# A change to a kernel

A Trainium2 kernel in Tile for eight cores. Each change is traced through the code before it is run; then its result is given, and at the end why.

## The inputs

From the reference program:

~~~python
D_MODEL = 2048
BATCH = 1
SEQ = 256
DEPTH = 1
N_META = 16
HEAD_DIM = 128
FOX_HEADS = 8
SB_HEADS = 8
FOX_WIDTH = FOX_HEADS * HEAD_DIM
SB_WIDTH = SB_HEADS * HEAD_DIM
D_FF = 5632
Q_BLOCK = 128
RMS_EPS = 1e-6
FFN_RESIDUAL_WEIGHT = 0.5
FORGET_BIAS_INIT = 3.0
IN_SIZES = [FOX_WIDTH, FOX_WIDTH, FOX_WIDTH, FOX_HEADS,
            SB_WIDTH, SB_WIDTH, SB_WIDTH,
            D_MODEL, D_MODEL]
IN_PROJ_WIDTH = sum(IN_SIZES)
IN_SPLIT_POINTS = [int(v) for v in np.cumsum(IN_SIZES)[:-1]]
kernel_name = "hybrid_fox_stickbreak_macaron"
_drawn_inputs = setup_float32
def setup_float32(seed: int = 0) -> dict:
    key = jax.random.key(0)
    ks = jax.random.split(key, 20)
    f32 = jnp.float32
    nrm = lambda k, shape, fan_in: jax.random.normal(k, shape, f32) * (fan_in ** -0.5)
    gain = lambda k, shape: 1.0 + 0.02 * jax.random.normal(k, shape, f32)
    return {
        "x": jax.random.normal(ks[0], (BATCH, SEQ, D_MODEL), f32),
        "meta_tokens": jax.random.normal(ks[1], (N_META, D_MODEL), f32),
        "ffn1_norm": gain(ks[2], (DEPTH, D_MODEL)),
        "ffn1_w_gate": nrm(ks[3], (DEPTH, D_MODEL, D_FF), D_MODEL),
        "ffn1_w_up": nrm(ks[4], (DEPTH, D_MODEL, D_FF), D_MODEL),
        "ffn1_w_down": nrm(ks[5], (DEPTH, D_FF, D_MODEL), D_FF),
        "mix_norm": gain(ks[6], (DEPTH, D_MODEL)),
        "w_in": nrm(ks[7], (DEPTH, D_MODEL, IN_PROJ_WIDTH), D_MODEL),
        "b_forget": FORGET_BIAS_INIT + 0.1 * jax.random.normal(ks[8], (DEPTH, FOX_HEADS), f32),
        "fox_q_norm": gain(ks[9], (DEPTH, FOX_HEADS, HEAD_DIM)),
        "fox_k_norm": gain(ks[10], (DEPTH, FOX_HEADS, HEAD_DIM)),
        "w_branch_fox": nrm(ks[11], (DEPTH, FOX_WIDTH, D_MODEL), FOX_WIDTH),
        "w_branch_sb": nrm(ks[12], (DEPTH, SB_WIDTH, D_MODEL), SB_WIDTH),
        "w_out": nrm(ks[13], (DEPTH, D_MODEL, D_MODEL), D_MODEL),
        "ffn2_norm": gain(ks[14], (DEPTH, D_MODEL)),
        "ffn2_w_gate": nrm(ks[15], (DEPTH, D_MODEL, D_FF), D_MODEL),
        "ffn2_w_up": nrm(ks[16], (DEPTH, D_MODEL, D_FF), D_MODEL),
        "ffn2_w_down": nrm(ks[17], (DEPTH, D_FF, D_MODEL), D_FF),
    }
def setup_float32(seed=0):
    import zlib
    import numpy as np
    out = dict(_drawn_inputs(seed))
    spreads = {}
    factors = {'ffn1_norm': 6.221,
     'mix_norm': 5.869,
     'b_forget': 19.374,
     'fox_q_norm': 8.0,
     'fox_k_norm': 8.0,
     'ffn2_norm': 7.493}
    for name, (base, spread) in spreads.items():
        noise = np.random.default_rng([zlib.crc32(name.encode()), seed]).standard_normal(out[name].shape)
        drawn = base * np.exp(spread * noise) if base else spread * noise
        out[name] = __import__('jax').numpy.asarray(drawn.astype(out[name].dtype))
    for name, factor in factors.items():
        out[name] = (out[name] * factor).astype(out[name].dtype)
    return out
def setup_inputs():
    return {k: jnp.asarray(v).astype(jnp.bfloat16) for k, v in setup_float32(0).items()}
~~~

## The kernel

This version passes the check below. Parts that the changes do not touch are left out, as marked.

~~~python
# ... lines 1 to 3 stand in the diff
BF = mybir.dt.bfloat16
F32 = mybir.dt.float32
I32 = mybir.dt.int32
ACT = mybir.ActivationFunctionType
OP = mybir.AluOpType
AX = mybir.AxisListType
ALL = ("core_a", "core_b", "hbm")
EPS = 1e-6
L = 272
NEG = -1.0e30
SCALE = 128 ** -0.5
def input_shard_spec():
    d2 = (None, None, ALL)
    d1 = (None, ALL)
    return {
# ... lines 19 to 31 stand in the diff
            shared[name] = sp.tile(shape, BF, name=name)
            return shared[name]
        ha = sh("ha", [128, 8, 2 * L])
        hb = sh("hb", [128, 8, 2 * L])
        hc = sh("hc", [128, 8, L])
        hd = sh("hd", [128, 4, L])
        hA = sh("hA", [128, 8, L])
        hB = sh("hB", [128, 8, L])
        oA = sh("oA", [128, 8, 256])
        oB = sh("oB", [128, 8, 256])
        xg = sh("xg", [128, 16, L])
        pr1 = sp.tile([128, 8, 3], F32, name="pr1")
        pr2 = sp.tile([128, 8, 2], F32, name="pr2")
# ... lines 45 to 52 stand in the diff
    def t(shape, dt, name, tag=None, bufs=None):
        kw = {}
        if tag:
            kw["tag"] = tag
        if bufs:
            kw["bufs"] = bufs
        return sp.tile(shape, dt, name=name, **kw)
    cnt = [0]
    def bank(dt=F32):
        cnt[0] += 1
        return pp.tile([128, 512 if dt == F32 else 1024], dt, name=f"pb{cnt[0]}", tag="bank")
    loads = []
    def load(dst, src, depth=4):
        i = nc.sync.dma_start(out=dst, in_=src)
        if len(loads) >= depth:
            tc.add_manual_dep(i.ins, loads[-depth].ins.name,
                              mybir.DependencyInfo(mybir.DependencyClass.Sync, mybir.DependencyReason.DATA),
                              reason="bound the loads in flight")
        loads.append(i)
        return i
    def bcast(dst, src, pat, sizes=None):
        s = sems.pop(0)
        kw = {"sizes": sizes} if sizes else {}
        inc = cc.remote_dma_broadcast_einops(dst, src, remote_sem=s, repeat=pat, **kw)
        return lambda: cc.wait_inc(s, inc, acquire=[dst])
    x = ins["x"]
    xv = x[0, :, :].rearrange("(t p) f -> p t f", p=128)
    xt = t([128, 2, 2048], BF, "xt", "x8")
    xm = t([32, 2048], BF, "xm", "w4")
    nc.sync.dma_start(out=xm[0:16, :], in_=ins["meta_tokens"][:, :])
# ... lines 83 to 89 stand in the diff
        w1.append([w[:, k, :, :] for k in range(4)])
    w1 = [k for c in w1 for k in c]
    ident = t([128, 128], BF, "ident")
# ... lines 93 to 100 stand in the diff
    V.memset(onesf[:], 1.0)
    V.memset(onesb[:], 1.0)
    G.memset(mfox[:], 0.0)
    G.affine_select(out=mfox[:], in_=mfox[:], compare_op=OP.is_ge, fill=NEG, base=0, pattern=[[-1, 128]], channel_multiplier=1)
    G.memset(msb[:], 0.0)
    G.affine_select(out=msb[:], in_=msb[:], compare_op=OP.is_gt, fill=NEG, base=0, pattern=[[-1, 128]], channel_multiplier=1)
    def gu1_load(p):
        w1 = []
        for c in range(2):
            w = t([128, 8, 2, 256], BF, f"{p}w1{c}", f"wqk{c}")
            for h in range(2):
                for s, nm in enumerate((f"{p}_w_gate", f"{p}_w_up")):
                    r0 = c * 1024 + h * 512
                    load(w[:, 4 * h:4 * h + 4, s, :], ins[nm][0, r0:r0 + 512, 0:256].rearrange("(k p) n -> p k n", p=128))
            w1 += [w[:, k, :, :] for k in range(8)]
        return w1
    def gu2_load(p, between=lambda: None):
        w2 = []
        for c in range(4):
            w = t([128, 4, 960], BF, f"{p}w2{c}", f"w2{c}")
            for h in range(2):
                for s, nm in enumerate((f"{p}_w_gate", f"{p}_w_up")):
                    r0 = c * 512 + h * 256
                    load(w[:, 2 * h:2 * h + 2, s * 512:s * 512 + 448], ins[nm][0, r0:r0 + 256, 256:704].rearrange("(k p) n -> p k n", p=128))
            w2.append(w)
            if c == 0:
                between()
        return w2
# ... lines 129 to 134 stand in the diff
            G.dma_start(out=d[r * 16:(r + 1) * 16, :, :], in_=wr[r, 640:704, :].rearrange("(c p) n -> p c n", p=16))
    def down_load(p):
        w = ins[f"{p}_w_down"][0, :, :].rearrange("(r q) n -> q r n", q=704)
        tiles = []
        for j in range(5):
            d = t([128, 8, 256], BF, f"{p}wd{j}", f"wd{j}")
            for h in range(2):
                load(d[:, 4 * h:4 * h + 4, :], w[j * 128:(j + 1) * 128, 4 * h:4 * h + 4, :])
            tiles.append(d)
        d = t([128, 4, 256], BF, f"{p}wdr", "wdr")
        tiles.append(d)
        return tiles
# ... lines 147 to 164 stand in the diff
        P.transpose(pm[:, 18 * k:18 * k + 17], xm[0:17, k * 128:(k + 1) * 128], ident[0:17, 0:17])
    pmv = pm[:, 0:288].rearrange("p (k c) -> p k c", c=18)
    S1 = t([128, 4], F32, "S1")
    V.memset(S1[:], 1.0)
    A.activation(oB[0:16, :, :].rearrange("p r f -> p (r f)"), xm[0:16, :], ACT.Square, accum_out=S1[0:16, 2:3])
    g1 = t([128, 16], F32, "g1")
    V.tensor_copy(g1[:], pmv[:, :, 16])
    V.tensor_tensor(xg[:, :, 0:16], pmv[:, :, 0:16], g1[:].rearrange("p (k a) -> p k a", a=1).broadcast_to([128, 16, 16]), op=OP.mult)
    S1c = t([128, 2, 4], F32, "S1c")
    junk = oA[:].rearrange("p r f -> p (r f)")
    def xpose(q):
        px = [bank(BF), bank(BF)]
        for k in range(4):
            for tt in range(2):
                P.transpose(px[k % 2][:, k // 2 * 256 + tt * 128:k // 2 * 256 + tt * 128 + 128], xt[:, tt, (q * 4 + k) * 128:(q * 4 + k + 1) * 128], ident[:])
        for k in range(4):
            kk = q * 4 + k
            src = px[k % 2][:, k // 2 * 256:k // 2 * 256 + 256]
            if k % 2 == 0:
                V.tensor_scalar(xg[:, kk, 16:L], src, g1[:, kk:kk + 1], None, op0=OP.mult)
            else:
                A.activation(xg[:, kk, 16:L], src, ACT.Copy, scale=g1[:, kk:kk + 1])
    def xsquare(q):
        for tt in range(2):
            A.activation(junk[:, 0:512], xt[:, tt, q * 512:(q + 1) * 512], ACT.Square, accum_out=S1c[:, tt, q:q + 1])
    def rsqrt(dst, src, n, name, pre=None):
        xe = t([128, n], F32, name + "xe", "nrxe%d" % n)
        ti = t([128, n], I32, name + "ti", "nrti%d" % n)
        t1 = t([128, n], F32, name + "t1", "nrt1%d" % n)
        if pre is not None:
            V.tensor_scalar(xe[:], src, pre, EPS, op0=OP.mult, op1=OP.add)
            src = xe[:]
        V.tensor_scalar(ti[:], src.bitcast(I32), 1, None, op0=OP.logical_shift_right)
        V.tensor_scalar(dst.bitcast(I32), ti[:], -1.0, float(0x5F3759DF), op0=OP.mult, op1=OP.add)
        for _ in range(2):
            V.tensor_tensor(t1[:], dst, dst, op=OP.mult)
# ... lines 201 to 216 stand in the diff
            if places:
                A.copy(rb[:, off:off + n], dst)
        if not places:
            A.copy(rb[:], ps[:, 0:width])
        return rb
    own = [t([128, 2, L], BF, "own0"), t([128, 2, L], BF, "own1"), t([128, L], BF, "own2"), t([64, L], BF, "own3")]
    def glu(dst, pg, pu, rbg, rbu, np_, n, name):
        tg = t([128, L], F32, name + "tg", "tg", bufs=2)
        vu = t([128, L], F32, name + "vu", "vu", bufs=2)
        V.tensor_tensor(tg[0:np_, 0:n], pg, rbg, op=OP.mult)
        A.activation(tg[0:np_, 0:n], tg[0:np_, 0:n], ACT.Silu)
        V.tensor_tensor(vu[0:np_, 0:n], pu, rbu, op=OP.mult)
        V.tensor_tensor(dst, tg[0:np_, 0:n], vu[0:np_, 0:n], op=OP.mult)
    def ffn_gu(p, w1, w2, wd, pass1, rhs, n, get_rb):
        b1 = [bank() for _ in range(4)]
        def step1(k, off, wd, ap):
            for j in range(2):
                for s in range(2):
                    P.matmul(b1[2 * j + s][:, off:off + wd], lhsT=w1[k][:, s, j * 128:(j + 1) * 128], rhs=ap, start=k == 0, stop=k == 15)
        pass1(step1)
        b2 = [bank() for _ in range(4)]
        rb = None
        for k in range(16):
            for j in range(2):
                for s in range(2):
                    P.matmul(b2[2 * j + s][:, 0:n], lhsT=w2[k // 4][:, k % 4, s * 512 + j * 128:s * 512 + (j + 1) * 128], rhs=rhs(k), start=k == 0, stop=k == 15)
            if k == 5:
                rb = get_rb([b[:, 272:512] for b in b1])
                for j in range(2):
                    glu(own[0][:, j, 0:n], b1[2 * j][:, 0:n], b1[2 * j + 1][:, 0:n], rb[:, 0:n], rb[:, 0:n], 128, n, f"{p}a{j}")
        w_a = bcast(ha[:, :, 0:2 * n].rearrange("p r (j f) -> p r j f", j=2), own[0][:, :, 0:n], "R p j f -> S p R j f")
        rest_load(p, wd[5])
        pair_up(w2)
        for j in range(2):
            glu(own[1][:, j, 0:n], b2[2 * j][:, 0:n], b2[2 * j + 1][:, 0:n], rb[:, 0:n], rb[:, 0:n], 128, n, f"{p}b{j}")
        w_b = bcast(hb[:, :, 0:2 * n].rearrange("p r (j f) -> p r j f", j=2), own[1][:, :, 0:n], "R p j f -> S p R j f")
        w_a()
        b3 = [bank() for _ in range(3)]
        for k in range(16):
            P.matmul(b3[2][:, 0:n], lhsT=w2[k // 4][:, k % 4, 384:512], rhs=rhs(k), start=k == 0, stop=k == 15)
        glu(own[3][:, 0:n], b3[2][0:64, 0:n], b3[2][64:128, 0:n], rb[0:64, 0:n], rb[64:128, 0:n], 64, n, f"{p}d")
        w_d = bcast(hd[:, :, 0:n], own[3][:, 0:n], "R (c p) f -> S (R p) c f", {"p": 16})
        for i in range(2):
            for k in range(16):
                P.matmul(b3[i][:, 0:n], lhsT=w2[k // 4][:, k % 4, 256 + 512 * i:384 + 512 * i], rhs=rhs(k), start=k == 0, stop=k == 15)
        w_b()
        glu(own[2][:, 0:n], b3[0][:, 0:n], b3[1][:, 0:n], rb[:, 0:n], rb[:, 0:n], 128, n, f"{p}c")
        w_c = bcast(hc[:, :, 0:n], own[2][:, 0:n], "R p f -> S p R f")
        w_d()
        w_c()
    def hid_tiles(n):
        out = []
        for h, base in ((ha, 0), (hb, 2)):
            for j in range(2):
                for r in range(8):
                    out.append((base + j, r, h[:, r, j * n:(j + 1) * n]))
        for c in range(4):
            out.append((5, c, hd[:, c, 0:n]))
        for r in range(8):
            out.append((4, r, hc[:, r, 0:n]))
        return out
    r1 = t([128, 4], F32, "r1")
    d1 = []
    def ffn1_pass1(step):
# ... lines 281 to 283 left out
        for q in range(4):
            for k in range(4):
                step(q * 4 + k, 0, L, xg[:, q * 4 + k, :])
            if q < 2:
                xpose(q + 2)
                xsquare(q + 1)
        xsquare(3)
        V.tensor_reduce(S1[:, 0:2], S1c[:], axis=AX.X, op=OP.add)
        rsqrt(r1[:, 0:3], S1[:, 0:3], 3, "n1", pre=1.0 / 2048)
# ... lines 293 to 304 stand in the diff
        for tt in range(2):
            P.transpose(pr[:, m * 272 + 16 + tt * 128:m * 272 + 144 + tt * 128], xo[:, tt, m * 128:(m + 1) * 128], ident[:])
    xres = t([128, 2, L], F32, "xres", "xres")
    xresg = t([128, 2, L], F32, "xresg", "hg")
# ... lines 309 to 321 stand in the diff
                load(wgt[m][i][:, 4 * h:4 * h + 4, :], wi[:, m, 4 * h:4 * h + 4, bass.ds(pid * 256 + o, 256)])
    wbr = [t([128, 8, 256], BF, f"wbr{i}", ("w4", "w4b")[i]) for i in range(2)]
    for i, nm in enumerate(("w_branch_fox", "w_branch_sb")):
        v = ins[nm][0, :, :].rearrange("(r p) n -> p r n", p=128)
        for h in range(2):
            load(wbr[i][:, 4 * h:4 * h + 4, :], v[:, 4 * h:4 * h + 4, :])
    wo = t([128, 16, 256], BF, "wo", "x8")
    for h in range(4):
        load(wo[:, 4 * h:4 * h + 4, :], ins["w_out"][0, h * 512:(h + 1) * 512, :].rearrange("(k p) n -> p k n", p=128))
# ... lines 331 to 333 left out
    h1res = t([128, 2, L], F32, "h1res")
    sqh = t([128, 2, L], BF, "sqh", "sqh")
    HT = hid_tiles(L)
    w_h = []
    pds = [bank(), bank()]
    def down1(m, lo, hi):
        for i in range(lo, hi):
            wt, r, ap = HT[i]
            P.matmul(pds[m][:, 0:L], lhsT=wd1[wt][:, r, m * 128:(m + 1) * 128], rhs=ap, start=i == 0, stop=i == 43)
# ... lines 343 to 345 left out
    for m in range(2):
        pd = pds[m]
        if m == 1:
            down1(1, 20, 44)
        V.scalar_tensor_tensor(hs[:, m, :], pd[:, 0:L], gq[:, m:m + 1], xresg[:, m, :], op0=OP.mult, op1=OP.add)
        w_h.append(bcast((hA, hB)[m][:], hs[:, m, :], "R p f -> S p R f"))
        V.scalar_tensor_tensor(h1res[:, m, :], pd[:, 0:L], 0.5, xres[:, m, :], op0=OP.mult, op1=OP.add)
        A.activation(sqh[:, m, :], h1res[:, m, :], ACT.Square)
        if m == 1:
# ... lines 355 to 393 stand in the diff
    for m in range(2):
        G.tensor_scalar(h1g[:, m, :], h1res[:, m, :], sm[:, 2 + m:3 + m], None, op0=OP.mult)
    ssum = t([128, 4], F32, "ssum")
    ms2 = t([128, 4], F32, "ms2")
    r2 = t([128, 4], F32, "r2")
    V.tensor_reduce(ssum[:, 0:3], pr1[:].rearrange("p r c -> p c r"), axis=AX.X, op=OP.add)
# ... lines 400 to 559 stand in the diff
        pb = [bank(), bank()]
# ... lines 561 to 573 stand in the diff
        w()
    h2res = t([128, 2, 256], F32, "h2res", "tgt")
    xgf = xg[:].rearrange("p a b -> p (a b)")
    h2 = [xgf[:, i * 2048:(i + 1) * 2048].rearrange("p (r j f) -> p r j f", r=8, j=2) for i in range(2)]
    h2both = xgf[:, 0:4096].rearrange("p (h r j f) -> p r j h f", h=2, r=8, j=2)
    sqh2 = t([128, 2, 256], BF, "sqh2", "sqh")
    waits = []
    for i in range(2):
        po = bank()
        for m in range(2):
            for kk in range(16):
                r, j = kk // 2, kk % 2
                P.matmul(po[:, m * 128:(m + 1) * 128], lhsT=wo[:, kk, m * 128:(m + 1) * 128], rhs=mg[i][:, r, j * 128:(j + 1) * 128], start=kk == 0, stop=kk == 15)
# ... lines 587 to 595 stand in the diff
    wd2 = down_load("ffn2")
    def ffn2_pass1(step):
        for k in range(16):
            step(k, 0, 128, h2[0][:, k // 2, k % 2, :])
            if k == 3:
                pq = bank()
                for i in range(2):
                    for m in range(2):
                        P.matmul(pq[:, i:i + 1], lhsT=sqh2[:, m, i * 128:(i + 1) * 128], rhs=onesb[:, 0:1], start=m == 0, stop=m == 1)
                sown2 = t([128, 2], F32, "sown2")
                V.tensor_copy(sown2[:], pq[:, 0:2])
                bcast(pr2[:], sown2[:], "R p f -> S p R f")()
# ... lines 608 to 610 left out
        V.tensor_reduce(s3[:], pr2[:].rearrange("p r c -> p c r"), axis=AX.X, op=OP.add)
        r3 = t([128, 2], F32, "r3")
        rsqrt(r3[:], s3[:], 2, "n4", pre=1.0 / 2048)
        d4.extend(diags(r3, [(0, 0, 128), (1, 128, 128)], "rb3"))
    d4 = []
    ffn_gu("ffn2", w1b, w2b, wd2, ffn2_pass1, lambda k: h2both[:, k // 2, k % 2, :, :], 256, lambda pl: spread(d4, "rb3", 256, pl))
    res = t([128, 2, 256], F32, "res", "xres")
    for i in range(2):
        pr_ = bank()
        for m in range(2):
            P.transpose(pr_[:, m * 128:(m + 1) * 128], h2res[:, m, i * 128:(i + 1) * 128], identf[:])
        A.copy(res[:, i, :], pr_[:, 0:256])
    HT = hid_tiles(256)
    out = outs[0]
    for i in range(2):
        pd = bank()
        for q, (wt, r, ap) in enumerate(HT):
            P.matmul(pd[:, 0:256], lhsT=ap[:, i * 128:(i + 1) * 128], rhs=wd2[wt][:, r, :], start=q == 0, stop=q == 43)
        fo = t([128, 256], BF, f"fo{i}", f"snd{i}")
        V.scalar_tensor_tensor(fo[:], pd[:, 0:256], 0.5, res[:, i, :], op0=OP.mult, op1=OP.add)
        fin = (oA, oB)[i]
        bcast(fin[:], fo[:], "R p f -> S p R f")()
        nc.sync.dma_start(out=out[0, i * 128:(i + 1) * 128, :].rearrange("p (r f) -> p r f", r=8), in_=fin[:])
~~~

## The check

Each version is built for the chip and then run in the instruction-level simulator with its race detector on. The run must end, and the outputs must be finite and agree with the reference within bounds. A version can fail by a data race, a semaphore race, a deadlock, NaN or inf, wrong values, a read of memory that it has not written, or a refusal by the build. The simulator fills memory that was never written with NaN and refuses most reads of bytes that still belong to an earlier tile. Tile gives a tile its slot at its first write; tiles of one tag take their slots in the order in which the code first writes them, while other ready work may be reordered; a deadlock over slots is found when the kernel is built.

## Change 1, to the kernel above

~~~diff
--- before.py
+++ after.py
@@ -1,3 +1,4 @@
+import numpy as np
 import concourse.bass as bass
 import concourse.tile as tile
 from concourse import mybir
@@ -19,13 +20,18 @@
         "ffn1_w_gate": d2, "ffn1_w_up": d2, "ffn1_w_down": d2,
         "ffn2_w_gate": d2, "ffn2_w_up": d2, "ffn2_w_down": d2,
         "w_branch_fox": d2, "w_branch_sb": d2, "w_out": d2,
-        "mix_norm": d1, "ffn2_norm": d1, "b_forget": d1,
-        "fox_q_norm": (None, ALL, None), "fox_k_norm": (None, ALL, None),
+        "mix_norm": d1, "ffn2_norm": d1,
     }
 def kernel(tc, ins, outs):
     nc = tc.nc
     pid = nc.sync.partition_id()
-    pida = nc.scalar.partition_id()
+    kinds = np.zeros((8, 128, 4), np.float32)
+    kinds[:4, :, 0] = 1.0
+    kinds[4:, :, 1] = 1.0
+    kinds[:4, :, 2] = 1.0 / 128
+    kinds[:4, :, 3] = EPS
+    kinds[4:, :, 3] = 1.0
+    kinds = nc.inline_tensor(kinds, name="head_kind")
     with tc.sbuf_pool(name="sb", bufs=1) as sp, tc.psum_pool(name="ps", bufs=8) as pp:
         shared = {}
         def sh(name, shape):
@@ -45,8 +51,8 @@
         aps = [t[:] for t in shared.values()] + [pr1[:], pr2[:]]
         with tc.collective(replica_groups=[list(range(8))], shared_outs=aps, sems=24) as cc:
             with tc.manual_schedule():
-                body(tc, nc, ins, outs, sp, pp, cc, pid, pida, shared, pr1, pr2)
-def body(tc, nc, ins, outs, sp, pp, cc, pid, pida, S, pr1, pr2):
+                body(tc, nc, ins, outs, sp, pp, cc, pid, kinds, shared, pr1, pr2)
+def body(tc, nc, ins, outs, sp, pp, cc, pid, kinds, S, pr1, pr2):
     V, A, P, G = nc.vector, nc.scalar, nc.tensor, nc.gpsimd
     ha, hb, hc, hd, hA, hB, oA, oB, xg = (S[n] for n in ("ha", "hb", "hc", "hd", "hA", "hB", "oA", "oB", "xg"))
     sems = list(cc.sems)
@@ -83,7 +89,7 @@
     nc.scalar.dma_start(out=xm[16:17, :], in_=ins["ffn1_norm"][:, :])
     w1 = []
     for c in range(4):
-        (nc.sync if c else nc.scalar).dma_start(out=xt[:, :, c * 512:(c + 1) * 512], in_=xv[:, :, c * 512:(c + 1) * 512])
+        nc.sync.dma_start(out=xt[:, :, c * 512:(c + 1) * 512], in_=xv[:, :, c * 512:(c + 1) * 512])
         w = t([128, 4, 2, 256], BF, f"ffn1w1{c}", f"w1{c}")
         for s, nm in enumerate(("ffn1_w_gate", "ffn1_w_up")):
             nc.sync.dma_start(out=w[:, :, s, :], in_=ins[nm][0, c * 512:(c + 1) * 512, 0:256].rearrange("(k p) n -> p k n", p=128))
@@ -93,8 +99,11 @@
     identf = t([128, 128], F32, "identf")
     onesf = t([128, 128], F32, "onesf")
     onesb = t([128, 128], BF, "onesb")
-    mfox = t([128, 128], F32, "mfox")
+    mfox = t([128, 128], BF, "mfox")
     msb = t([128, 128], BF, "msb")
+    mask = t([128, 128], BF, "mask")
+    tri = t([128, L], BF, "tri")
+    kd = t([128, 4], F32, "kd")
     for idt in (ident, identf):
         G.memset(idt[:], 0.0)
         G.affine_select(out=idt[:], in_=idt[:], compare_op=OP.not_equal, fill=1.0, base=0, pattern=[[-1, 128]], channel_multiplier=1)
@@ -129,6 +138,8 @@
     def pair_up(w2):
         for w in w2:
             V.tensor_copy(w[:, :, 448:512], w[:, :, 896:960])
+    G.memset(tri[:], 1.0)
+    G.affine_select(out=tri[:], in_=tri[:], compare_op=OP.is_ge, fill=0.0, base=0, pattern=[[1, L]], channel_multiplier=-1)
     def rest_load(p, d):
         wr = ins[f"{p}_w_down"][0, :, :].rearrange("(r q) n -> r q n", q=704)
         for r in range(8):
@@ -147,18 +158,20 @@
     wi = ins["w_in"][0, :, :].rearrange("(r m p) n -> p m r n", m=2, p=128)
     xo = t([128, 2, 256], BF, "xo")
     xmo = t([16, 256], BF, "xmo")
-    wf = t([128, 2, 8, 1], BF, "wf")
-    small = t([128, 8], BF, "small")
+    wf = t([128, 2, 8, 2], BF, "wf")
+    small = t([128, 10], BF, "small")
     def small_loads():
         load(xo[:], xv[:, :, bass.ds(pid * 256, 256)])
         load(xmo[:], ins["meta_tokens"][:, bass.ds(pid * 256, 256)])
         for m in range(2):
-            load(wf[:, m, :, :], wi[:, m, :, bass.ds(pid + 3072, 1)])
+            load(wf[:, m, :, :], wi[:, m, :, bass.ds(pid * 2 + 3072, 2)])
+        load(kd[:], kinds[bass.ds(pid, 1), :, :].rearrange("a p c -> (a p) c"))
+        h0 = (pid % 4) * 2
+        load(small[:, 4:6], ins["fox_q_norm"][0, bass.ds(h0, 2), :].rearrange("a p -> p a"))
+        load(small[:, 6:8], ins["fox_k_norm"][0, bass.ds(h0, 2), :].rearrange("a p -> p a"))
+        load(small[:, 8:10], ins["b_forget"][:, bass.ds(h0, 2)].broadcast_to([128, 2]))
     G.dma_start(out=small[:, 0:2], in_=ins["mix_norm"][:, :].rearrange("a (m p) -> (a p) m", p=128))
     G.dma_start(out=small[:, 2:4], in_=ins["ffn2_norm"][:, :].rearrange("a (m p) -> (a p) m", p=128))
-    G.dma_start(out=small[:, 4:5], in_=ins["fox_q_norm"][0, :, :].rearrange("a p -> p a"))
-    G.dma_start(out=small[:, 5:6], in_=ins["fox_k_norm"][0, :, :].rearrange("a p -> p a"))
-    G.dma_start(out=small[:, 6:7], in_=ins["b_forget"][:, :].broadcast_to([128, 1]))
     w2 = gu2_load("ffn1", small_loads)
     pm = bank(BF)
     for k in range(16):
@@ -201,16 +214,16 @@
             V.scalar_tensor_tensor(t1[:], t1[:], -0.5, src, op0=OP.mult, op1=OP.mult)
             V.scalar_tensor_tensor(dst, t1[:], 1.5, dst, op0=OP.add, op1=OP.mult)
         return src
-    def diags(r, cols, name):
+    def diags(r, cols, name, tag="diag"):
         out = []
         for i, (c, off, n) in enumerate(cols):
-            d = t([128, 128], F32, f"{name}d{i}", f"diag{i}")
+            d = t([128, 128], F32, f"{name}d{i}", f"{tag}{i}")
             V.tensor_scalar(d[:, 0:n], identf[:, 0:n], r[:, c:c + 1], None, op0=OP.mult)
             out.append((d, off, n))
         return out
-    def spread(ds, name, width, places=None):
+    def spread(ds, name, width, places=None, tag="rb", bufs=2):
         ps = None if places else bank()
-        rb = t([128, width], F32, name, "rb", bufs=2)
+        rb = t([128, width], F32, name, tag, bufs=bufs)
         for i, (d, off, n) in enumerate(ds):
             dst = places[i][:, 0:n] if places else ps[:, off:off + n]
             P.matmul(dst, lhsT=onesf[:], rhs=d[:, 0:n], start=True, stop=True)
@@ -293,12 +306,15 @@
         d1.extend(diags(r1, [(0, 16, 128), (1, 144, 128), (2, 0, 16)], "rb1"))
     wd1 = down_load("ffn1")
     ffn_gu("ffn1", w1, w2, wd1, ffn1_pass1, lambda k: xg[:, k, :], L, lambda pl: spread(d1, "rb1", L, pl))
-    sm = t([128, 8], F32, "sm")
-    V.tensor_copy(sm[:, 0:7], small[:, 0:7])
-    gq = t([128, 4], F32, "gq")
-    V.tensor_scalar(gq[:, 0:2], sm[:, 0:2], 0.5, None, op0=OP.mult)
-    V.tensor_tensor(gq[:, 2:3], sm[:, 4:5], sm[:, 5:6], op=OP.mult)
-    V.tensor_scalar(gq[:, 3:4], sm[:, 6:7], -1.0, None, op0=OP.mult)
+    sm = t([128, 10], F32, "sm")
+    V.tensor_copy(sm[:], small[:])
+    gq = t([128, 8], F32, "gq")
+    V.tensor_scalar(gq[:, 0:4], sm[:, 0:4], 0.5, None, op0=OP.mult)
+    V.tensor_tensor(gq[:, 4:6], sm[:, 4:6], sm[:, 6:8], op=OP.mult)
+    V.tensor_scalar(gq[:, 4:6], gq[:, 4:6], kd[:, 0:1], kd[:, 1:2], op0=OP.mult, op1=OP.add)
+    V.tensor_scalar(mask[:], mfox[:], kd[:, 0:1], None, op0=OP.mult)
+    V.scalar_tensor_tensor(mask[:], msb[:], kd[:, 1:2], mask[:], op0=OP.mult, op1=OP.add)
+    V.tensor_scalar(gq[:, 6:7], kd[:, 0:1], NEG, None, op0=OP.mult)
     pr = bank(BF)
     for m in range(2):
         P.transpose(pr[:, m * 272:m * 272 + 16], xmo[:, m * 128:(m + 1) * 128], ident[0:16, 0:16])
@@ -309,13 +325,13 @@
     for m in range(2):
         A.copy(xres[:, m, :], pr[:, m * 272:(m + 1) * 272])
         A.activation(xresg[:, m, :], pr[:, m * 272:(m + 1) * 272], ACT.Copy, scale=sm[:, m:m + 1])
-    wqk = [t([128, 8, 6, 128], BF, f"wqk{m}", f"wqk{m}") for m in range(2)]
+    wqk = [t([128, 8, 3, 256], BF, f"wqk{m}", f"wqk{m}") for m in range(2)]
     wgt = [[t([128, 8, 256], BF, f"wgt{m}{i}", f"w1{2 * m + i}") for i in range(2)] for m in range(2)]
-    offs = (0, 1024, 3080, 4104, 2048, 5128)
+    col0 = pid * 256 + (pid // 4) * 2056
     for m in range(2):
-        for i, o in enumerate(offs):
+        for i in (1, 0, 2):
             for h in range(2):
-                load(wqk[m][:, 4 * h:4 * h + 4, i, :], wi[:, m, 4 * h:4 * h + 4, bass.ds(pid * 128 + o, 128)])
+                load(wqk[m][:, 4 * h:4 * h + 4, i, :], wi[:, m, 4 * h:4 * h + 4, bass.ds(col0 + 1024 * i, 256)])
     for i, o in enumerate((6152, 8200)):
         for m in range(2):
             for h in range(2):
@@ -355,39 +371,28 @@
             w_h[0]()
     kt = [(0, 128), (128, 128), (256, 16)]
     QT = [(16, 144), (144, 272)]
-    wff = t([128, 2, 8], F32, "wff")
-    V.tensor_copy(wff[:], wf[:, :, :, 0])
-    wfb = t([128, 8, 128], BF, "wfb", "tgt")
-    V.tensor_copy(wfb[:], wf[:, 1, :, :].broadcast_to([128, 8, 128]))
     h1g = t([128, 2, L], F32, "h1g", "hg")
     bq = [bank() for _ in range(6)]
     pq = bank()
     sown = t([128, 4], F32, "sown")
     V.memset(sown[:], 256.0)
-    facc = t([128, L], F32, "facc", "facc")
-    def facc_add(r):
-        if r == 0:
-            V.tensor_scalar(facc[:], hA[:, r, :], wff[:, 0, r:r + 1], None, op0=OP.mult)
-        else:
-            V.scalar_tensor_tensor(facc[:], hA[:, r, :], wff[:, 0, r:r + 1], facc[:], op0=OP.mult, op1=OP.add)
-    def cmm(m, r, i):
-        P.matmul(bq[i][:, 0:L], lhsT=wqk[m][:, r, i, :], rhs=(hA, hB)[m][:, r, :], start=m == 0 and r == 0, stop=m == 1 and r == 7)
-    for r in range(8):
-        for i in range(6):
-            cmm(0, r, i)
-        if r == 2:
-            for i, (o, n) in enumerate(kt):
+    HH = (hA, hB)
+    def proj(m, i):
+        for r in range(8):
+            P.matmul(bq[i][:, 0:L], lhsT=wqk[m][:, r, i // 2, (i % 2) * 128:(i % 2) * 128 + 128], rhs=HH[m][:, r, :], start=m == 0 and r == 0, stop=m == 1 and r == 7)
+    for n_, i in enumerate((2, 3, 0, 1, 4, 5)):
+        proj(0, i)
+        if n_ == 1:
+            for c, (o, n) in enumerate(kt):
                 for m in range(2):
-                    P.matmul(pq[0:n, i:i + 1], lhsT=sqh[:, m, o:o + n], rhs=onesb[:, 0:1], start=m == 0, stop=m == 1)
+                    P.matmul(pq[0:n, c:c + 1], lhsT=sqh[:, m, o:o + n], rhs=onesb[:, 0:1], start=m == 0, stop=m == 1)
             V.tensor_copy(sown[:, 0:2], pq[:, 0:2])
             V.tensor_copy(sown[0:16, 2:3], pq[0:16, 2:3])
             w_s = bcast(pr1[:], sown[:, 0:3], "R p f -> S p R f")
             w_h[1]()
             w_s()
-            for q in range(8):
-                facc_add(q)
-    shA = t([128, 128], F32, "shA")
-    shB = t([128, 128], F32, "shB")
+    shA = t([128, 128], F32, "shA", "diagb0")
+    shB = t([128, 128], F32, "shB", "diagb1")
     for sh_, base in ((shA, -16), (shB, 112)):
         G.memset(sh_[:], 0.0)
         G.affine_select(out=sh_[:], in_=sh_[:], compare_op=OP.not_equal, fill=1.0, base=base, pattern=[[-1, 128]], channel_multiplier=1)
@@ -400,160 +405,176 @@
     V.tensor_scalar(ms2[:, 0:3], ssum[:, 0:3], 1.0 / 2048, EPS, op0=OP.mult, op1=OP.add)
     rsqrt(r2[:, 0:3], ms2[:, 0:3], 3, "n2")
     d2 = diags(r2, [(0, 0, 128), (1, 128, 128), (2, 256, 16)], "rb2")
-    sqq = t([128, 2, L], BF, "sqq", "sqh")
-    qf = t([128, L], BF, "qf")
-    kf = t([128, L], BF, "kf")
-    qs = t([128, L], BF, "qs")
-    ks = t([128, L], BF, "ks")
-    vT = [t([128, L], BF, f"vT{i}") for i in range(2)]
-    mse = t([128, 8], F32, "mse")
-    sff = t([128, 8], F32, "sff")
-    ff = t([128, 8], F32, "ff")
-    for r in range(8):
-        cmm(1, r, 0)
-    A.activation(sqq[:, 0, :], bq[0][:, 0:L], ACT.Square)
-    for r in range(8):
-        cmm(1, r, 1)
-    A.activation(sqq[:, 1, :], bq[1][:, 0:L], ACT.Square)
+    sqq = t([128, 4, L], BF, "sqq")
+    qk = t([128, 4, L], BF, "qk")
+    vT = t([128, 2, L], BF, "vT", "sqh")
+    mse = t([128, 5], F32, "mse")
+    sff = t([128, 10], F32, "sff")
+    ff = t([128, 10], F32, "ff")
+    for i in (2, 3, 0, 1):
+        proj(1, i)
+        A.activation(sqq[:, i, :], bq[i][:, 0:L], ACT.Square)
+        if i < 2:
+            A.activation(qk[:, i, :], bq[i][:, 0:L], ACT.Copy, scale=gq[:, 4 + i:5 + i])
     rb2 = spread(d2, "rb2", L)
-    A.activation(qf[:], bq[0][:, 0:L], ACT.Copy, scale=gq[:, 2:3])
     P.matmul(pq[:, 8:9], lhsT=shA[:], rhs=ms2[:, 0:1], start=True, stop=False)
     P.matmul(pq[:, 8:9], lhsT=shB[:], rhs=ms2[:, 1:2], start=False, stop=True)
     P.matmul(pq[:, 9:10], lhsT=shA[:], rhs=ms2[:, 1:2], start=True, stop=False)
     P.matmul(pq[:, 9:10], lhsT=shB[:], rhs=ms2[:, 2:3], start=False, stop=True)
     V.memset(sff[:], 1.0)
-    V.tensor_scalar(mse[:, 0:2], pq[:, 8:10], EPS, None, op0=OP.mult)
-    V.tensor_scalar(mse[:, 2:5], ms2[:, 0:3], EPS, None, op0=OP.mult)
-    for r in range(8):
-        cmm(1, r, 2)
-    P.matmul(pq[:, 16:17], lhsT=sqq[:, 0, 16:144], rhs=onesb[:, 0:1], start=True, stop=True)
-    P.matmul(pq[:, 17:18], lhsT=sqq[:, 0, 144:272], rhs=onesb[:, 0:1], start=True, stop=True)
-    for i, (o, n) in enumerate(kt):
-        P.matmul(pq[0:n, 18 + i:19 + i], lhsT=sqq[:, 1, o:o + n], rhs=onesb[:, 0:1], start=True, stop=True)
-    V.scalar_tensor_tensor(qs[:], bq[2][:, 0:L], SCALE, rb2[:], op0=OP.mult, op1=OP.mult)
-    for r in range(8):
-        cmm(1, r, 3)
-    V.scalar_tensor_tensor(sff[:, 0:4], pq[:, 16:20], 1.0 / 128, mse[:, 0:4], op0=OP.mult, op1=OP.add)
-    V.scalar_tensor_tensor(sff[0:16, 4:5], pq[0:16, 20:21], 1.0 / 128, mse[0:16, 4:5], op0=OP.mult, op1=OP.add)
-    rsqrt(ff[:, 0:5], sff[:, 0:5], 5, "n3")
-    d3 = diags(ff, [(2, 0, 128), (3, 128, 128), (4, 256, 16)], "fkb")
-    V.tensor_tensor(ks[:], bq[3][:, 0:L], rb2[:], op=OP.mult)
-    V.tensor_scalar(ff[:, 0:2], ff[:, 0:2], SCALE, None, op0=OP.mult)
-    for r in range(8):
-        cmm(1, r, 4)
-    P.matmul(pq[:, 128:128 + L], lhsT=onesf[:], rhs=facc[:], start=True, stop=False)
-    for r in range(8):
-        P.matmul(pq[:, 128:128 + L], lhsT=wfb[:, r, :], rhs=hB[:, r, :], start=False, stop=r == 7)
-    fl = t([128, L], F32, "fl", "vu", bufs=2)
-    V.tensor_tensor(fl[:], pq[:, 128:128 + L], rb2[:], op=OP.mult)
-    spf = t([128, L], F32, "spf", "spz0")
-    A.activation(spf[:], fl[:], ACT.Softplus, scale=-1.0, bias=gq[:, 3:4])
-    D = t([128, L], F32, "D")
-    V.tensor_tensor_scan(D[:], spf[:], spf[:], 0.0, op0=OP.add, op1=OP.bypass)
-    Dm = [t([128, L], F32, f"Dm{i}") for i in range(2)]
-    for i, (o, nk) in enumerate(QT):
-        G.tensor_tensor(Dm[i][:, o:o + 128], D[:, o:o + 128], mfox[:], op=OP.add)
-        G.tensor_copy(Dm[i][:, 0:o], D[:, 0:o])
-    fkb = spread(d3, "fkb", L)
-    V.tensor_tensor(kf[:], bq[1][:, 0:L], fkb[:], op=OP.mult)
-    for r in range(8):
-        cmm(1, r, 5)
-    pz, pl = bank(), bank()
-    zo = (0, 144)
-    for i, (o, nk) in enumerate(QT):
-        c = zo[i]
-        P.matmul(pz[:, c:c + nk], lhsT=qs[:, o:o + 128], rhs=ks[:, 0:nk], start=True, stop=False)
-        P.matmul(pz[:, c + o:c + o + 128], lhsT=ident[:], rhs=msb[:], start=False, stop=True)
-    for i, (o, nk) in enumerate(QT):
-        P.matmul(pl[:, zo[i]:zo[i] + nk], lhsT=qf[:, o:o + 128], rhs=kf[:, 0:nk], start=True, stop=True)
-    spz = []
-    for i, (o, nk) in enumerate(QT):
-        s = t([128, L], F32, f"spz{i}", f"spz{i}")
-        A.activation(s[:, 0:nk], pz[:, zo[i]:zo[i] + nk], ACT.Softplus)
-        spz.append(s)
-    Vt = [t([128, 3, 128], BF, f"V{i}") for i in range(2)]
-    V.tensor_tensor(vT[0][:], bq[4][:, 0:L], rb2[:], op=OP.mult)
-    sig = [t([128, 2, 256], BF, f"sig{i}") for i in range(2)]
-    def gate_mm(i, m2, pg):
+    V.tensor_scalar(mse[:, 0:2], pq[:, 8:10], kd[:, 3:4], None, op0=OP.mult)
+    V.tensor_scalar(mse[:, 2:5], ms2[:, 0:3], kd[:, 3:4], None, op0=OP.mult)
+    proj(1, 4)
+    for h in range(2):
+        for c, (o, nk) in enumerate(QT):
+            P.matmul(pq[:, 16 + 4 * h + c:17 + 4 * h + c], lhsT=sqq[:, h, o:o + 128], rhs=onesb[:, 0:1], start=True, stop=True)
+        for c, (o, n) in enumerate(kt):
+            cc_ = 18 + 4 * h + c if c < 2 else 24 + h
+            P.matmul(pq[0:n, cc_:cc_ + 1], lhsT=sqq[:, 2 + h, o:o + n], rhs=onesb[:, 0:1], start=True, stop=True)
+    for h in range(2):
+        V.scalar_tensor_tensor(sff[:, 4 * h:4 * h + 4], pq[:, 16 + 4 * h:20 + 4 * h], kd[:, 2:3], mse[:, 0:4], op0=OP.mult, op1=OP.add)
+        V.scalar_tensor_tensor(sff[0:16, 8 + h:9 + h], pq[0:16, 24 + h:25 + h], kd[0:16, 2:3], mse[0:16, 4:5], op0=OP.mult, op1=OP.add)
+    for c, (o, n) in enumerate(kt):
         for kk in range(16):
             m, r = kk // 8, kk % 8
-            P.matmul(pg[:, m2 * 256:(m2 + 1) * 256], lhsT=wgt[m][i][:, r, m2 * 128:(m2 + 1) * 128], rhs=(hA, hB)[m][:, r, 16:L], start=kk == 0, stop=kk == 15)
-    def gate_out(i, pg):
-        tgt = t([128, 2, 256], F32, f"tgt{i}", "tgt")
-        for m2 in range(2):
-            V.tensor_tensor(tgt[:, m2, :], pg[:, m2 * 256:(m2 + 1) * 256], rb2[:, 16:L], op=OP.mult)
-        A.activation(sig[i][:], tgt[:], ACT.Tanh, scale=0.5)
-        G.tensor_scalar(sig[i][:], sig[i][:], 0.5, 0.5, op0=OP.mult, op1=OP.add)
-    def fox(i):
+            P.matmul(pq[0:n, 32 + 2 * c:34 + 2 * c], lhsT=HH[m][:, r, o:o + n], rhs=wf[:, m, r, :], start=kk == 0, stop=kk == 15)
+    A.copy(vT[:, 0, :], bq[4][:, 0:L])
+    proj(1, 5)
+    rsqrt(ff[:], sff[:], 10, "n3")
+    dk = []
+    for h in range(2):
+        dk.append(diags(ff, [(4 * h + 2, 0, 128), (4 * h + 3, 128, 128), (8 + h, 256, 16)], f"fk{h}", ("diag", "diagb")[h]))
+    A.copy(vT[:, 1, :], bq[5][:, 0:L])
+    fl = t([128, 3, 2], F32, "fl")
+    spf = t([128, 3, 2], F32, "spf")
+    sph = t([128, 2, 3, 2], BF, "sph")
+    V.memset(fl[:], 0.0)
+    V.tensor_tensor(fl[:, 0:2, :], pq[:, 32:36].rearrange("p (a b) -> p a b", a=2), r2[:, 0:2].rearrange("p (a b) -> p a b", b=1).broadcast_to([128, 2, 2]), op=OP.mult)
+    V.tensor_scalar(fl[0:16, 2, :], pq[0:16, 36:38], r2[0:16, 2:3], None, op0=OP.mult)
+    V.tensor_tensor(fl[:], fl[:], sm[:, 8:10].rearrange("p (a b) -> p a b", a=1).broadcast_to([128, 3, 2]), op=OP.add)
+    A.activation(spf[:], fl[:], ACT.Softplus, scale=-1.0)
+    V.tensor_scalar(ff[:, 0:2], ff[:, 0:2], SCALE, None, op0=OP.mult)
+    V.tensor_scalar(ff[:, 4:6], ff[:, 4:6], SCALE, None, op0=OP.mult)
+    V.tensor_scalar(spf[:], spf[:], kd[:, 0:1], None, op0=OP.mult)
+    V.tensor_copy(sph[:, 0, :, :], spf[:])
+    V.tensor_tensor(sph[:, 1, :, :], spf[:], sph[:, 0, :, :], op=OP.subtract)
+    sig = [t([128, 2, 2, 128], F32, f"sig{i}", ("tgt", "sgb")[i]) for i in range(2)]
+    pg = [None, None]
+    def gate_mm(half, i, m2):
+        if pg[half] is None:
+            pg[half] = bank()
+        c = 2 * i + m2
+        o = QT[half][0]
+        for kk in range(16):
+            m, r = kk // 8, kk % 8
+            P.matmul(pg[half][:, c * 128:(c + 1) * 128], lhsT=wgt[m][i][:, r, m2 * 128:(m2 + 1) * 128], rhs=HH[m][:, r, o:o + 128], start=kk == 0, stop=kk == 15)
+    def gate_out(half):
+        o = QT[half][0]
+        V.tensor_tensor(sig[half][:].rearrange("p a b c -> p (a b) c"), pg[half][:].rearrange("p (a c) -> p a c", a=4), rb2[:, o:o + 128].rearrange("p (a c) -> p a c", a=1).broadcast_to([128, 4, 128]), op=OP.mult)
+        A.activation(sig[half][:], sig[half][:], ACT.Tanh, scale=0.5)
+    gate_mm(0, 0, 0)
+    fkb = []
+    for h in range(2):
+        fkb.append(spread(dk[h], f"fkb{h}", L, tag=f"Tb{h}", bufs=1))
+        V.tensor_tensor(qk[:, 2 + h, :], bq[2 + h][:, 0:L], fkb[h][:], op=OP.mult)
+    D = []
+    for h in range(2):
+        pD = bank()
+        n_ = 0
+        for c, (o, n) in enumerate(kt):
+            for part in range(2):
+                P.matmul(pD[:, o:L], lhsT=sph[:, part, c, h:h + 1].broadcast_to([128, 128]), rhs=tri[:, 0:L - o], start=n_ == 0, stop=n_ == 5)
+                n_ += 1
+        D.append(t([128, L], F32, f"D{h}"))
+        A.copy(D[h][:], pD[:, 0:L])
+    gate_mm(0, 0, 1)
+    pl = []
+    zo = (0, 144)
+    for h in range(2):
+        b = bank()
+        for i, (o, nk) in enumerate(QT):
+            c = zo[i]
+            P.matmul(b[:, c:c + nk], lhsT=qk[:, h, o:o + 128], rhs=qk[:, 2 + h, 0:nk], start=True, stop=False)
+            P.matmul(b[:, c + o:c + o + 128], lhsT=ident[:], rhs=mask[:], start=False, stop=True)
+        pl.append(b)
+    T = [[t([128, L], F32, f"T{i}{h}", (("tg", "vu")[h] if i == 0 else f"Tb{h}"), bufs=2 if i == 0 else 1) for h in range(2)] for i in range(2)]
+    sp_ = [[t([128, L], F32, f"sp{i}{h}", f"sp{i}{h}") for h in range(2)] for i in range(2)]
+    e_ = [[t([128, L], BF, f"e{i}{h}", f"e{i}{h}") for h in range(2)] for i in range(2)]
+    mx = t([128, 4], F32, "mx")
+    su = t([128, 4], F32, "su")
+    def logits(i, h):
         o, nk = QT[i]
-        T = t([128, L], F32, f"T{i}", "tg", bufs=2)
-        V.scalar_tensor_tensor(T[:, 0:nk], pl[:, zo[i]:zo[i] + nk], ff[:, i:i + 1], Dm[i][:, 0:nk], op0=OP.mult, op1=OP.add)
-        mx = t([128, 1], F32, f"mx{i}")
-        V.tensor_reduce(mx[:], T[:, 0:nk], axis=AX.X, op=OP.max, negate=True)
-        e = t([128, L], BF, f"e{i}", f"e{i}")
-        sm_ = t([128, 1], F32, f"sme{i}")
-        A.activation(e[:, 0:nk], T[:, 0:nk], ACT.Exp, bias=mx[:, 0:1], accum_out=sm_[:])
-        return e, sm_
-    def sb(i):
-        o, nk = QT[i]
-        inc = t([128, L], F32, f"inc{i}", f"inc{i}")
-        V.tensor_tensor_scan(inc[:, 0:nk][:, ::-1], spz[i][:, 0:nk][:, ::-1], spz[i][:, 0:nk][:, ::-1], 0.0, op0=OP.add, op1=OP.bypass)
-        V.tensor_tensor(inc[:, 0:nk], pz[:, zo[i]:zo[i] + nk], inc[:, 0:nk], op=OP.subtract)
-        w = t([128, L], BF, f"w{i}", f"w{i}")
-        A.activation(w[:, 0:nk], inc[:, 0:nk], ACT.Exp)
-        return w
-    def fnorm(i, e, sm_):
+        V.scalar_tensor_tensor(T[i][h][:, 0:nk], pl[h][:, zo[i]:zo[i] + nk], ff[:, 4 * h + i:4 * h + i + 1], D[h][:, 0:nk], op0=OP.mult, op1=OP.add)
+        A.activation(sp_[i][h][:, 0:nk], T[i][h][:, 0:nk], ACT.Softplus, scale=kd[:, 1:2], bias=gq[:, 6:7])
+    def rowmax(i):
         nk = QT[i][1]
-        rs = t([128, 1], F32, f"rs{i}")
-        V.reciprocal(rs[:], sm_[:])
-        pn = t([128, L], BF, f"pn{i}", f"pn{i}")
-        V.tensor_scalar(pn[:, 0:nk], e[:, 0:nk], rs[:, 0:1], None, op0=OP.mult)
-        return pn
-    def vtrans(i):
+        for h in range(2):
+            V.tensor_reduce(mx[:, 2 * i + h:2 * i + h + 1], T[i][h][:, 0:nk], axis=AX.X, op=OP.max)
+        V.tensor_scalar(mx[:, 2 * i:2 * i + 2], mx[:, 2 * i:2 * i + 2], kd[:, 0:1], None, op0=OP.mult)
+    def weights(i):
+        nk = QT[i][1]
+        for h in range(2):
+            r_ = sp_[i][h][:, 0:nk][:, ::-1]
+            V.tensor_tensor_scan(r_, r_, r_, mx[:, 2 * i + h:2 * i + h + 1], op0=OP.add, op1=OP.bypass)
+        for h in range(2):
+            V.tensor_tensor(T[i][h][:, 0:nk], T[i][h][:, 0:nk], sp_[i][h][:, 0:nk], op=OP.subtract)
+            A.activation(e_[i][h][:, 0:nk], T[i][h][:, 0:nk], ACT.Exp, accum_out=su[:, 2 * i + h:2 * i + h + 1])
+    def normalize(i):
+        nk = QT[i][1]
+        s = su[:, 2 * i:2 * i + 2]
+        V.tensor_scalar(s, s, kd[:, 0:1], kd[:, 1:2], op0=OP.mult, op1=OP.add)
+        V.reciprocal(s, s)
+        for h in range(2):
+            V.tensor_scalar(e_[i][h][:, 0:nk], e_[i][h][:, 0:nk], su[:, 2 * i + h:2 * i + h + 1], None, op0=OP.mult)
+    Vt = [t([128, 3, 128], BF, f"V{i}") for i in range(2)]
+    def vtrans(h):
         pv = bank(BF)
         for j, (o, n) in enumerate(kt):
-            P.transpose(pv[0:n, j * 128:(j + 1) * 128], vT[i][:, o:o + n], ident[:])
-        A.copy(Vt[i][:, 0:2, :], pv[:, 0:256].rearrange("p (a b) -> p a b", a=2))
-        A.copy(Vt[i][0:16, 2, :], pv[0:16, 256:384])
+            P.transpose(pv[0:n, j * 128:(j + 1) * 128], vT[:, h, o:o + n], ident[:])
+        for j, (o, n) in enumerate(kt):
+            A.activation(Vt[h][0:n, j, :], pv[0:n, j * 128:(j + 1) * 128], ACT.Copy, scale=r2[0:n, j:j + 1])
     w_o = []
-    def attend(i, ws):
+    def attend(i):
         o, nk = QT[i]
         po, pt = bank(), bank(BF)
         os_ = t([128, 2, 128], BF, f"os{i}", f"snd{i}")
         kts = [(a, min(n, nk - a)) for a, n in kt if a < nk]
         nf = len(kts) - 1
         pT = t([128, 2, 3, 128], BF, f"pT{i}")
-        for h in (1, 0):
+        ptv = pt[:, 0:768].rearrange("p (h j c) -> p h j c", h=2, j=3)
+        for h in range(2):
             for j, (a, n) in enumerate(kts):
-                P.transpose(pt[0:n, h * 384 + j * 128:h * 384 + (j + 1) * 128], ws[h][:, a:a + n], ident[:])
-            cp = V.tensor_copy if h else A.copy
-            cp(pT[:, h, 0:nf, :], pt[:, h * 384:h * 384 + nf * 128].rearrange("p (a b) -> p a b", a=nf))
-            cp(pT[0:16, h, nf, :], pt[0:16, h * 384 + nf * 128:h * 384 + nf * 128 + 128])
-        for h in (1, 0):
+                P.transpose(ptv[0:n, h, j, :], e_[i][h][:, a:a + n], ident[:])
+        V.tensor_copy(pT[:, 0, 0:nf, :], ptv[:, 0, 0:nf, :])
+        V.tensor_copy(pT[0:16, :, nf, :], ptv[0:16, :, nf, :])
+        V.tensor_copy(pT[:, 1, 0:nf, :], ptv[:, 1, 0:nf, :])
+        for h in range(2):
             for j, (a, n) in enumerate(kts):
                 P.matmul(po[:, h * 128:(h + 1) * 128], lhsT=Vt[h][0:n, a // 128, :], rhs=pT[0:n, h, j, :], start=j == 0, stop=j == len(kts) - 1)
         A.copy(os_[:], po[:, 0:256].rearrange("p (a b) -> p a b", a=2))
         w_o.append(bcast((oA, oB)[i][:].rearrange("p r (a b) -> p r a b", a=2), os_[:], "R p a b -> S p R a b"))
-    pgF, pgS = bank(), bank()
-    gate_mm(0, 0, pgF)
-    w0 = sb(0)
-    e0 = fox(0)
+    logits(0, 0)
+    logits(0, 1)
+    rowmax(0)
+    logits(1, 0)
+    logits(1, 1)
+    weights(0)
+    rowmax(1)
+    gate_mm(0, 1, 0)
     vtrans(0)
-    V.tensor_tensor(vT[1][:], bq[5][:, 0:L], rb2[:], op=OP.mult)
     vtrans(1)
-    gate_mm(0, 1, pgF)
-    w1_ = sb(1)
-    p0 = fnorm(0, *e0)
-    e1 = fox(1)
-    attend(0, (p0, w0))
-    gate_mm(1, 0, pgS)
-    p1 = fnorm(1, *e1)
-    attend(1, (p1, w1_))
+    gate_mm(0, 1, 1)
+    weights(1)
+    normalize(0)
+    gate_mm(1, 0, 0)
+    attend(0)
+    normalize(1)
+    gate_mm(1, 0, 1)
+    attend(1)
+    gate_out(0)
+    gate_mm(1, 1, 0)
     w_o[0]()
     w_o[1]()
-    gate_out(0, pgF)
-    gate_mm(1, 1, pgS)
-    gate_out(1, pgS)
     mg = [ha[:, :, 0:256], hb[:, :, 0:256]]
     waits = []
     for i in range(2):
@@ -561,13 +582,18 @@
         o = (oA, oB)[i]
         for s in range(2):
             for m in range(2):
-                for r in range(8):
-                    P.matmul(pb[s][:, m * 128:(m + 1) * 128], lhsT=wbr[s][:, r, m * 128:(m + 1) * 128], rhs=o[:, r, s * 128:(s + 1) * 128], start=r == 0, stop=r == 7)
+                for kk in range(8):
+                    r, j = 4 * s + kk // 2, kk % 2
+                    P.matmul(pb[s][:, m * 128:(m + 1) * 128], lhsT=wbr[s][:, kk, m * 128:(m + 1) * 128], rhs=o[:, r, j * 128:(j + 1) * 128], start=kk == 0, stop=kk == 7)
+        if i == 0:
+            gate_mm(1, 1, 1)
+        else:
+            gate_out(1)
         ms_ = t([128, 2, 128], BF, f"ms{i}", f"snd{i}")
-        ta = t([128, 2, 128], F32, f"ta{i}", "inc0")
-        tb = t([128, 2, 128], F32, f"tb{i}", "inc1")
-        V.tensor_tensor(ta[:], pb[0][:, 0:256].rearrange("p (a b) -> p a b", a=2), sig[0][:, :, i * 128:(i + 1) * 128], op=OP.mult)
-        V.tensor_tensor(tb[:], pb[1][:, 0:256].rearrange("p (a b) -> p a b", a=2), sig[1][:, :, i * 128:(i + 1) * 128], op=OP.mult)
+        ta = t([128, 2, 128], F32, f"ta{i}", "sp00")
+        tb = t([128, 2, 128], F32, f"tb{i}", "sp01")
+        V.scalar_tensor_tensor(ta[:], sig[i][:, 0, :, :], 1.0, pb[0][:, 0:256].rearrange("p (a b) -> p a b", a=2), op0=OP.add, op1=OP.mult)
+        V.scalar_tensor_tensor(tb[:], sig[i][:, 1, :, :], 1.0, pb[1][:, 0:256].rearrange("p (a b) -> p a b", a=2), op0=OP.add, op1=OP.mult)
         V.tensor_tensor(ms_[:], ta[:], tb[:], op=OP.add)
         waits.append(bcast(mg[i].rearrange("p r (a b) -> p r a b", a=2), ms_[:], "R p a b -> S p R a b"))
     for w in waits:
@@ -587,9 +613,9 @@
         h2s = t([128, 2, 128], BF, f"h2s{i}", f"snd{i}")
         c0 = 16 + i * 128
         for m in range(2):
-            V.scalar_tensor_tensor(h2s[:, m, :], po[:, m * 128:(m + 1) * 128], sm[:, 2 + m:3 + m], h1g[:, m, c0:c0 + 128], op0=OP.mult, op1=OP.add)
+            V.scalar_tensor_tensor(h2s[:, m, :], po[:, m * 128:(m + 1) * 128], gq[:, 2 + m:3 + m], h1g[:, m, c0:c0 + 128], op0=OP.mult, op1=OP.add)
         waits.append(bcast(h2[i], h2s[:], "R p j f -> S p R j f"))
-        V.tensor_tensor(h2res[:, :, i * 128:(i + 1) * 128], po[:, 0:256].rearrange("p (a b) -> p a b", a=2), h1res[:, :, c0:c0 + 128], op=OP.add)
+        V.scalar_tensor_tensor(h2res[:, :, i * 128:(i + 1) * 128], po[:, 0:256].rearrange("p (a b) -> p a b", a=2), 0.5, h1res[:, :, c0:c0 + 128], op0=OP.mult, op1=OP.add)
         A.activation(sqh2[:, :, i * 128:(i + 1) * 128], h2res[:, :, i * 128:(i + 1) * 128], ACT.Square)
     for w in waits:
         w()
~~~

### Trace

1. Hunks in order.
- Imports and inputs: numpy, an inline table `kinds` [8,128,4], and `fox_q_norm`, `fox_k_norm`, `b_forget` leave the shard spec. `pida` goes.
- Loads: `xt` chunk 0 moves to sync; `mfox` becomes BF; `mask`, `tri`, `kd` are new; `wf` holds 2 columns and `small` 10.
- Helpers: `diags` gets a tag, `spread` gets a tag and bufs.
- Scalars: `sm`, `gq` widen; `mask` is blended. `wqk` is [128,8,3,256], loaded from `col0`.
- Projections: `proj`, with `facc` and `wfb` gone; `shA`/`shB` use tags diagb0/1.
- Attention: one path for both kinds; banks `pD`, `pl`, `pg[half]`; tags Tb, sp, e, sgb.
- Branch: `kk` over `4*s + kk//2`; gates as tanh+1, with 0.5 applied at `w_out`.

2. Indices. `col0 = pid * 256 + (pid // 4) * 2056`: pid 0 gives 0, pid 3 gives 768, pid 4 gives 3080 (the SB q start: 3072+8), pid 7 gives 3848. With i=2 the last column is 3848+2048+256 = 6152, exactly the end of SB v. `wf` reads 3072+2*pid: cores 4 to 7 read columns 3080 to 3087, which exist and are finite. `h0` is 0, 2, 4, 6 twice, inside 8 heads. In bounds.

3. First writes. `V.tensor_copy(sm[:], small[:])` now reads all 10 columns: 0:4 by the two G DMAs, 4:6, 6:8, 8:10 by `small_loads`, which `gu2_load` calls as `between`. `kd` is loaded there too, before `gq` uses it. The `(a p) c` merge of a one-row slice has strides 512 and 4, so it is regular. All closed.

4. Can the flags make NaN? `mask` is mfox*kd0 + msb*kd1: a zero times -1e30 is a zero, not NaN. In `sff`, fox gives sum/128 + ms2*EPS; SB gives 0*sum + ms2, so `ff` is the plain r2. Columns 16 to 23 of `pq` are all written (16,17,20,21 for q; 18,19,22,23 for k), and 24,25 only on rows 0:16, the rows read. Other rows of `sff` keep 1.0. Finite.

5. `pq` accumulation. A start clears the bits of the whole bank on the quadrants it writes, as the Trainium skill's PSUM page says, so these groups, which all touch the first quadrant and each have a start of their own, must not be open together. The shA/shB pairs finish before the next start; the `wf` groups run 16 matmuls each for c=0,1,2 without another start in that bank, and `proj(1,4)` writes `bq[4]`. Sound.

6. `pD`: `start=n_ == 0` covers columns 0:272; later terms cover 0:, 128:, 128:, 256:, 256:, all within already set bits. Rows 16 to 127 of c=2 hold softplus(-b), not zero. Do they leak? For c=2 the rhs is `tri[:, 0:16]`, and `tri` keeps j-p >= 0, so partitions 16 up are zero. The sum is the inclusive prefix that the scan gave. For SB `spf*kd0` makes it 0. The stationary operand has step 0; the Trainium skill's TensorE page puts FWL's column step between -1,023 and 1,024, which includes 0.

7. `pl`: i=0 occupies 0:144, its mask 16:144; i=1 occupies 144:416, its mask 288:416. The second start comes after the first pair has stopped. Multiplying the mask by `ff` keeps it near -1e28 or similar: finite and still far below any logit.

8. Softmax path, fox: softplus(0*T - 1e30) = 0, so the reversed scan starting at `mx` yields the row max everywhere; exp(T-max), sum, reciprocal. SB: `mx*0` = 0, scan is the inclusive suffix sum of softplus, exp(T-suffix), and `su*0+1` leaves weights unscaled. Same formulas as before. The scan is in place with identical input and output patterns, so each element is read before it is replaced; the initial operand is a [128,1] fp32 column. One scan operand form is new, and nothing printed refuses it.

9. Values v: `vT` is unscaled and `Vt` takes `scale=r2[0:n, j:j+1]`, tokens on partitions by then. Correct. `ptv` for i=0 has nf=1, i=1 nf=2; both tails are 16 rows, all written before the matmuls read `pT[0:n]`.

10. Branch: head kk sits in core kk//2 (fox) or 4+kk//2 (SB), slot kk%2, matching `wbr[s][:, kk]`. (1+tanh(x/2)) is twice the sigmoid; `gq[:, 2:4]` and the 0.5 in `h2res` undo it, while `h1g` still uses `sm[:, 2:4]`. `sig[half]` index c=2i+m2 agrees with its two middle dimensions. `gate_out(0)` precedes i=0's use, `gate_mm(1,1,1)` and `gate_out(1)` precede i=1's.

11. Banks: is there a slot deadlock? `pg[0]` lives from before `fkb` until `gate_out(0)`, with more than eight `bank()` calls between. Strict rotation would block. The unchanged `ffn_gu` of ffn2 already needs reuse of a freed bank (b1 four, `pq`, b2 four, with b1 live until k==5), so slots come from the free ones. Peak: at `pg[0]`'s first write bq2, bq3, perhaps bq5, pq and rb2's bank are live; later pg 2, pl 2, pv 2 at most before po/pt, whose predecessors need no later PE work to free. Closed.

12. Tags. Tb: `fkb[h]` is read by the `qk` multiply before `logits(1,h)` writes T. diagb: shA/shB are read before the fk1 diagonals. sqh: sqh, vT, sqh2 in that order. sp00/sp01: scans finish before `ta`/`tb`. tgt: sig0, then h2res after the branch. No cycle.

13. Space, bytes per partition. Shared tiles 49696; x8, w4, w4b 16384; w1 16384; wqk 24576; w2 30720; wd 22528: 160288. Constants with mask, tri, kd 2880; xo, xmo, wf, small 1632+12; own 3264; tg, vu 4352; rb 2176; diag and diagb 3072; xres, hg, h1res 6528; sqh 1088: 185292. sqq, qk 4352; D 2176; Tb 2176; tgt, sgb 4096; sp 4352; e 2176; V 1536; pT 3072; snd 1024: 210252. `hs`, made in left-out lines, 1088 if it has its own slot: 211340. Small tiles padded to 32 bytes about 1184: 212524. The limit of 224-16 KiB, less small reserves, is about 212,800. About 300 bytes remain; narrow, but it fits.

14. Engine rules. Every two-tensor V operation has at most one PSUM input (`pl` with D, `pb` with sig, `po` with h1res). GpSimd touches only SBUF. Pointer scalar pairs are both fp32. The number of broadcasts is unchanged, 20 of 24 semaphores. Their order among cores is unchanged: w_h, pr1, w_o, merged, h2.

15. Weighing. No fault follows from a printed line. The riskiest new access is the in-place reversed scan seeded by `mx`, closed by identical patterns in `V.tensor_tensor_scan(r_, r_, r_, ...)`; after it come the margin of about 300 bytes and the `%` and `//` register expressions. The forecast is that the check will be passed.

Verdict before the run: it passes the check (chance of passing: 78 in 100).

### Result

The version passed the check.

## Why change 1 passed

A near version deadlocked:

~~~text
concourse.bass_interp.DeadlockException: Deadlock detected!
Tile fk0d0_1014 (needed by I-1015, InstTensorScalarPtr from kernel.py::221) is waiting for a slot of tag 'diag0' of pool 'sb' (bufs=1); all of that tag's slots are held by rb2d0_867.
If the tiles on a line above must be live at the same time, raise bufs= for their tag or give some of them another tag.
Core 0, ins I-1017, InstTensorScalarPtr from kernel.py::221 deadlocked waiting for instruction I-1015, InstTensorScalarPtr from kernel.py::221 to start in instruction I-1017
[cut]
~~~

From that version to this one (the hunks that bear on the fault; 5 others are left out):

~~~diff
--- before.py
+++ after.py
@@ -417,4 +417,5 @@
         if i < 2:
             A.activation(qk[:, i, :], bq[i][:, 0:L], ACT.Copy, scale=gq[:, 4 + i:5 + i])
+    rb2 = spread(d2, "rb2", L)
     P.matmul(pq[:, 8:9], lhsT=shA[:], rhs=ms2[:, 0:1], start=True, stop=False)
     P.matmul(pq[:, 8:9], lhsT=shB[:], rhs=ms2[:, 1:2], start=False, stop=True)
@@ -563,5 +564,4 @@
     vtrans(0)
     vtrans(1)
-    rb2 = spread(d2, "rb2", L)
     gate_mm(0, 1, 1)
     weights(1)
~~~

The version holds because `rb2 = spread(d2, "rb2", L)` stands right after the q and k projections, ahead of `dk.append(diags(ff, ...` and of `spread(dk[h], ...)`. `d2` fills `diag0` to `diag2`, one slot each. Its readers are the matmuls of `spread`, and fk0's diagonals take the same tags. With those matmuls early on the TensorE queue, the slots come free before VectorE writes `fk0d0`.

In the near version `rb2 = spread(d2, "rb2", L)` came after `vtrans(1)`. VectorE's write of `fk0d0_1014` waited for `rb2d0_867` to be released. That release needed the matmuls of `spread(d2, ...)`, which stood behind those of `spread(dk[0], ...)` on TensorE, and these needed `fk0d0`. That is a closed cycle. The message gives its first half: `fk0d0_1014` waits for a slot of tag 'diag0', "all of that tag's slots are held by rb2d0_867". The TensorE half follows from the printed order.

The deciding rule comes from the code and the message: under `tc.manual_schedule()`, with bufs=1, a tile's last reader must be issued, on its own engine, before anything there that depends on the next tile of its tag. The original kernel kept it too, with `rb2 = spread(d2, "rb2", L)` before `d3 = diags(...)`.

On a chip. No chip run of this version is shown, and a pass in the simulator leaves that open.

The trace in hindsight. The forecast was right, but the trace did not close the risk that mattered. Step 12 lists tags Tb, diagb, sqh, sp00/sp01 and tgt and ends "No cycle", true of the code, yet skips `diag0` to `diag2`, where `d2` hands over to fk0. Step 11 treats slot deadlock for banks only. Step 15 names the reversed scan as the riskiest access.

One slip, step 13: "xo, xmo, wf, small 1632+12". The four tiles are 1024+512+64+20 = 1620 bytes, 1632 with `small` padded, so 12 are surplus and the margin is about 320.

That step also guesses at the left-out `hs`. The run settles its space doubt, the scan's operand form in step 8 and the register expressions, for build and simulator.

To carry over. When a change adds a second user of a one-buffer tag in a manually scheduled kernel, check, for each tag, that the old tile's last reader is issued on its engine before any instruction that depends on the new tile.
